# A change to a kernel

A Trainium2 kernel in raw Bass. Each change is traced through the code before it is run; then its result is given, and at the end why.

## The inputs

From the reference program:

~~~python
D_MODEL = 1024
BATCH = 1
SEQ = 256
DEPTH = 2
GRID_W = 64
CTX_LEN = 256
HEAD_DIM = 64
MIX_WIDTH = 1024
N_MOD = 9
FFN_HIDDEN = 2816
NORM_EPS = 1e-6
FOURIER_GROUPS = 4
FOURIER_WIDTH = FOURIER_GROUPS * HEAD_DIM
GLA_HEADS = 6
GLA_DK = 64
GLA_DV = 128
GLA_GATE_RANK = 16
GLA_TAU = 16.0
GLA_CHUNK = 64
CONV_GROUPS = 4
CONV_WIDTH = CONV_GROUPS * HEAD_DIM
CONV_TAPS = 3
DIFF_HEADS = 6
DIFF_DV = 2 * HEAD_DIM
Q_BLOCK = 128
ROPE_THETA = 10000.0
ROPE_AXIS_DIM = HEAD_DIM // 2
N_EVEN = (DEPTH + 1) // 2
N_ODD = DEPTH // 2
EVEN_SPLITS = (FOURIER_WIDTH, GLA_HEADS * GLA_DK, GLA_HEADS * GLA_DK, GLA_HEADS * GLA_DV, GLA_HEADS * GLA_DV, GLA_GATE_RANK, GLA_GATE_RANK)
EVEN_IN = sum(EVEN_SPLITS)
ODD_SPLITS = (CONV_WIDTH, CONV_WIDTH, CONV_WIDTH, DIFF_HEADS * 2 * HEAD_DIM, DIFF_HEADS * 2 * HEAD_DIM, DIFF_HEADS * DIFF_DV)
ODD_IN = sum(ODD_SPLITS)
N_MIXERS = 2
RET_QK_DIM = 256
RET_HEADS = D_MODEL // RET_QK_DIM
RET_V_DIM = 2 * RET_QK_DIM
RET_CHUNK = 128
def setup_inputs(seed=0):
    out = dict(first_inputs(seed))
    for name, value in second_inputs(seed + 1).items():
        if name != "x":
            out[name + "_2"] = value
    return out
def setup_inputs(seed=0):
    import zlib
    import numpy as np
    out = dict(_drawn_inputs(seed))
    spreads = {}
    factors = {'ada_b': 2.928,
     'norm_ffn1': 4.454,
     'norm_ffn2': 4.954,
     'gla_gate_b': 6.765,
     'gla_norm': 5.666,
     'conv_b': 187.438,
     'lambda_q1': 8.0,
     'lambda_k1': 8.0,
     'lambda_q2': 3.47,
     'diff_norm': 25.463,
     'rel_bias_2': 5.267}
    for name, (base, spread) in spreads.items():
        noise = np.random.default_rng([zlib.crc32(name.encode()), seed]).standard_normal(out[name].shape)
        drawn = base * np.exp(spread * noise) if base else spread * noise
        out[name] = jnp.asarray(drawn.astype(out[name].dtype))
    for name, factor in factors.items():
        out[name] = (out[name] * factor).astype(out[name].dtype)
    return out
~~~

## The kernel

This version passes the check below. Parts that the changes do not touch are left out, as marked.

~~~python
import math
from contextlib import ExitStack
import numpy as np
import concourse.bass as bass
from concourse import mybir
P = 128
F32 = mybir.dt.float32
F32R = mybir.dt.float32r
ALU = mybir.AluOpType
ACT = mybir.ActivationFunctionType
AX = mybir.AxisListType.X
D = 1024
KC = D // P
T = 256
TB = T // P
# ... lines 16 to 19 left out
EPS_LN = 1e-5
# ... lines 21 to 42 left out
XN, MID, TEMPS, WORK = 0, 32768, 90496, 106880
# ... lines 44 to 47 left out
        self.name, self.sem, self.step, self.value, self.at = name, sem, step, 0, {}
# ... lines 49 to 51 left out
    def then_inc(self, signal, *events):
        signal.value += signal.step
        for event in events:
            assert self.ins is None or signal.at[event] == signal.value, (signal.name, event)
            assert self.ins is not None or event not in signal.at, (signal.name, event)
            signal.at[event] = signal.value
        if self.ins is not None:
            self.ins.then_inc(signal.sem, signal.step)
# ... lines 60 to 65 left out
    def wait_ge(self, signal, event):
        if self.eng is None:
            return
        n = signal.at[event]
        if n > self.waited.get(signal.name, 0):
            self.eng.wait_ge(signal.sem, n)
            self.waited[signal.name] = n
    def matmul(self, out, lhsT, rhs, start, stop, loose=False):
        return Issued(self.eng and self.eng.matmul(out, lhsT, rhs, start=start, stop=stop, skip_group_check=loose))
    def transpose(self, out, in_):
        return Issued(self.eng and self.eng.transpose(out, in_, self.k.ident[:, :]))
    def activation(self, out, in_, func, scale=1.0, bias=0.0, accum=None):
        if accum is None:
            return Issued(self.eng and self.eng.activation(out, in_, func, bias=bias, scale=scale))
        return Issued(self.eng and self.eng.activation(out, in_, func, bias=bias, scale=scale, accum_out=accum))
    def tensor_tensor(self, out, a, b, op):
        return Issued(self.eng and self.eng.tensor_tensor(out, a, b, op))
# ... lines 83 to 86 left out
    def scalar_tensor_tensor(self, out, a, s, b, op0, op1):
        return Issued(self.eng and self.eng.scalar_tensor_tensor(out, a, s, b, op0, op1))
# ... lines 89 to 100 left out
    def bank(self, name, signal, event, hold=False, of=None):
        if of is not None:
            b = of[self.turns.get(of, 0) % len(of)]
            self.turns[of] = self.turns.get(of, 0) + 1
        else:
            while self.turn in self.holds:
                self.turn = (self.turn + 1) % 8
            b = self.turn
            self.turn = (b + 1) % 8
        if hold:
            self.holds.add(b)
        if b in self.used:
            self.wait_ge(*self.used[b])
        self.used[b] = (signal, event)
        self.k.bank_at[name] = b
        return self.k.psum[b]
# ... lines 117 to 128 left out
        at = (layer * MODS + part) * KC
        return self.mod_t[:, at:at + KC, :]
    def place(self, name, at, shape, dtype=F32):
        key = (name, at)
        if key not in self.placed:
            self.placed[key] = self.nc.alloc_sbuf_tensor_at(name, shape, dtype, offset=self.work + at)
        return self.placed[key]
    def out_of(self, name):
        return self.psum[self.bank_at[name]]
# ... lines 138 to 141 left out
def take(e, name, w, k0, kn, c0, cn, split=True, book=False):
# ... lines 143 to 146 left out
        u.name, u.index, u.kn, u.cn, u.split = name, len(k.stream), kn, cn, split
        u.src = w[k0 * P:(k0 + kn) * P, c0:c0 + cn].rearrange("(k p) c -> p k c", p=P)
# ... lines 149 to 187 left out
def dve_split(e, name, ahead=2):
    k = e.k
    end = min(k.units[name].turn + ahead + 1, len(k.split))
    while e.splits < end:
        u = k.split[e.splits]
        e.wait_ge(k.w_hi, u.index)
        e.tensor_tensor(u.lo_flat, u.raw_flat, u.hi_flat.bitcast(F32), ALU.subtract).then_inc(k.w_lo, u.index)
        e.splits += 1
# ... lines 196 to 202 left out
def project(e, u, c, x, n, bank, ks=range(KC), k0=0, start=True, stop=True):
    for kk in ks:
        wait_operand(e, x, kk)
        last = product3(e, bank[:, 0:n], u.hi[:, kk - k0, c:c + P], u.lo[:, kk - k0, c:c + P], x.hi[:, kk, 0:n],
                        x.lo[:, kk, 0:n], start and kk == ks[0], stop and kk == ks[-1])
    return last
def project_first(e, us, x, n, names, taken, aside={}, order=range(KC)):
# ... lines 210 to 219 left out
    for kk in order[1:]:
        if kk in aside:
            aside[kk](e)
        wait_operand(e, x, kk)
        for i in range(4):
            u, c = us[i // 2], (i % 2) * P
            last = product3(e, banks[i][:, 0:n], u.hi[:, kk, c:c + P], u.lo[:, kk, c:c + P], x.hi[:, kk, 0:n],
# ... lines 227 to 230 left out
def project_rows(e, u, x, tb, bank):
    for kk in range(KC):
        wait_operand(e, x, kk)
        last = product3(e, bank[:, 0:256], x.hi[:, kk, tb * P:(tb + 1) * P], x.lo[:, kk, tb * P:(tb + 1) * P],
# ... lines 235 to 238 left out
        bank = e.bank(names[q], *taken[q])
        project(e, u, q * P, x, n, bank).then_inc(e.k.product, names[q])
    u.last = names[1]
# ... lines 242 to 249 left out
    layer, at = divmod(i, MODS * 4)
    u = take(e, ("ada", i), k.io["ada_w"][layer], 0, KC, at * 256, 256, split=False)
    e.wait_ge(k.scalar, "cs")
    bank = e.bank(("ada", part), k.scalar, ("ada", part), hold=True) if c == 0 else k.out_of(("ada", part))
    for kk in range(KC):
        g = kk % 4
        mm = e.matmul(bank[32 * g:32 * g + 32, 0:256], k.cs[:, kk, 6 - 2 * c:38 - 2 * c], u.raw[:, kk, :], c == 0 and kk < 4,
                      c == 3 and kk >= 4, loose=True)
        if kk >= 4:
            mm.then_inc(k.product, ("ada", i, kk))
    u.last = ("ada", i, KC - 1)
# ... lines 261 to 269 left out
    bank = e.bank(("fold", part), k.vector, ("mod", part))
# ... lines 271 to 273 left out
        mm = e.matmul(bank[:, 8 * j:8 * j + 8], k.ada_rows[:, part % 2, j * P:(j + 1) * P], k.fold[:, :], True, True)
# ... lines 275 to 300 left out
    at = part * KC
# ... lines 302 to 343 left out
    for kk in range(1, KC - 1):
# ... lines 345 to 354 left out
def act_std(e, name, ncol, width, eps, stat, done):
    k = e.k
    e.wait_ge(k.product, done)
    e.activation(k.rs[:, 0:ncol], stat[:, 0:ncol], ACT.Sqrt, scale=1.0 / width,
                 bias=k.eps[:, 0:1] if eps == EPS_RMS else k.eps[:, 1:2]).then_inc(k.scalar, ("std", name))
def dve_diags(e, name, ncol):
    k = e.k
    e.wait_ge(k.scalar, ("std", name))
    e.reciprocal(k.rs2[:, 0:ncol], k.rs[:, 0:ncol]).then_inc(k.vector, ("rstd", name))
# ... lines 364 to 370 left out
def pe_keep_busy(e, n):
    k = e.k
    bank = e.bank("spare", None, None)
    del e.used[k.bank_at["spare"]]
    for _ in range(n):
        e.matmul(bank[:, 0:P], k.ident[:, :], k.ones[:, :], True, True)
def pe_rms_rows(e, nid, n, taken):
    k = e.k
    stat = e.bank(("stat", nid), k.scalar, ("std", nid))
    if e.ada_next >= ADA_STEPS:
        pe_keep_busy(e, 5)
    e.wait_ge(k.pooled, ("sum", nid, KC - 2))
    for tb in range(n // P):
        e.matmul(stat[:, tb:tb + 1], k.acc[:, tb * P:(tb + 1) * P], k.ones[:, 0:1], tb == 0, False, loose=True)
    e.wait_ge(k.scalar, ("square", nid, KC - 1))
    for tb in range(n // P):
        mm = e.matmul(stat[:, tb:tb + 1], k.sq[:, (KC - 1) % 2, tb * P:(tb + 1) * P], k.ones[:, 0:1], False, True, loose=True)
    mm.then_inc(k.product, ("stat", nid))
# ... lines 389 to 397 left out
def act_prenorm(e, nid, n, layer, part, first):
# ... lines 399 to 403 left out
    last = n // T - 1
    for kk in range(KC):
        for c in range(n // T):
            cs = slice(c * T, (c + 1) * T)
            e.wait_ge(k.vector, ("scaled", nid, kk, c))
            ins = e.activation(k.x.hi[:, kk, cs], k.tmp[:, kk % 2, cs], ACT.Identity, bias=k.mod(layer, part)[:, kk, c:c + 1])
            done = [("part", nid, kk, c)] + [(("x", nid), "hi", kk)] * (c == last)
            ins.then_inc(k.scalar, *done)
        if kk == 1:
            act_split(e, first, ahead=1)
def dve_prenorm(e, nid, n, layer, part, gain, first):
# ... lines 415 to 420 left out
    e.scalar_tensor_tensor(k.coef[:, :, :], k.mod(layer, part + 1), 1.0, g, ALU.add, ALU.mult).then_inc(
# ... lines 422 to 425 left out
    def scaled(kk):
# ... lines 427 to 429 left out
        for c in range(n // T):
            cs = slice(c * T, (c + 1) * T)
            done = [("scaled", nid, kk, c)] + [("scaled", nid, kk)] * (c == n // T - 1)
            e.scalar_tensor_tensor(k.tmp[:, kk % 2, cs], k.hT[:, kk, cs], k.coef[:, kk, c:c + 1], rows[:, cs],
                                   ALU.mult, ALU.mult).then_inc(k.vector, *done)
    scaled(0)
    for kk in range(KC):
# ... lines 437 to 448 left out
def dve_gate(e, stage, layer, part, factor):
# ... lines 450 to 452 left out
    e.tensor_scalar(k.gate[:, :, :], k.mod(layer, part), factor, ALU.mult).then_inc(k.vector, ("gate", stage))
def dve_gated(e, stage, half, kk, name, done, n):
    k = e.k
    bank = k.out_of(name)
    e.wait_ge(k.product, done)
    e.wait_ge(k.vector, ("gate", stage))
# ... lines 459 to 462 left out
    ins.then_inc(k.vector, ("h", stage, half, kk))
NORMED_BY = {"c0": 0, "att_out": 1, "c1": 2}
def dve_residual(e, stage, half, kk, name, done, first):
    k = e.k
    bank = k.out_of(name)
    e.wait_ge(k.product, done)
    if half == first:
        if stage in NORMED_BY:
            e.wait_ge(k.pooled, ("normed", NORMED_BY[stage], kk))
        ins = e.scalar_tensor_tensor(k.hT[:, kk, 0:T], k.hT[:, kk, 0:T], ALPHA, bank[:, 0:T], ALU.mult, ALU.add)
    else:
        e.wait_ge(k.vector, ("h", stage, half - 1, kk))
        ins = e.tensor_tensor(k.hT[:, kk, 0:T], k.hT[:, kk, 0:T], bank[:, 0:T], ALU.add)
# ... lines 476 to 483 stand in the diff
                k.pooled, ("total", which, kk))
        else:
            e.tensor_copy(k.acc[:, 0:T], k.hT[:, 0, 0:T]).then_inc(k.pooled, ("total", which, 0))
# ... lines 487 to 490 left out
def out_name(f, half, m):
    return (f, "out", half, m)
def pe_ffn(e, f, w_in, w_out, x, n, between, gate):
    k, e.ada_owed = e.k, True
    for half, (j0, jn) in enumerate(HALVES):
        for j in range(j0, j0 + jn, 2):
            names = [in_name(f, j, base, q) for base in range(2) for q in range(2)]
            taken = [(k.scalar, (f, "silu", j, q)) for q in range(2)] + [(k.vector, (f, "gated", j, q)) for q in range(2)]
# ... lines 499 to 503 left out
            else:
                for base in range(2):
                    u = take(e, (f, "in", j, base), w_in, 0, KC, base * FFN + j * P, 256)
                    pe_pair(e, u, x, n, names[2 * base:2 * base + 2], taken[2 * base:2 * base + 2])
            between(e)
# ... lines 509 to 511 left out
        for c in range(KC // 2):
            names = [out_name(f, half, 2 * c + q) for q in range(2)]
            banks = [e.bank(names[q], k.vector, ("h", f, half, 2 * c + q)) for q in range(2)]
            for part in range(2):
                u = take(e, (f, "out", half, c, part), w_out, j0 + part * hk, hk, c * 256, 256)
                for q in range(2):
                    project(e, u, q * P, hid, n, banks[q], range(part * hk, part * hk + hk), part * hk, part == 0,
# ... lines 519 to 524 stand in the diff
        e.wait_ge(k.product, in_name(f, j, 0, q))
        if j:
            e.wait_ge(k.vector, (f, "gated", j - 2, q))
        e.activation(k.sg[:, q, 0:n], k.out_of(in_name(f, j, 0, q))[:, 0:n], ACT.Silu).then_inc(k.scalar, (f, "silu", j, q))
    def hid_hi(half, j0, j, q):
        hid = hidden(k, (f, half))
        e.wait_ge(k.vector, (f, "gated", j, q))
        if half:
            e.wait_ge(k.product, (out_name(f, 0, KC - 1), 1))
        e.activation(hid.hi[:, j - j0 + q, 0:n], k.tmp[:, q, 0:n], ACT.Copy).then_inc(k.scalar, (hid.tag, "hi", j - j0 + q))
    for half, (j0, jn) in enumerate(HALVES):
        for j in range(j0, j0 + jn, 2):
# ... lines 537 to 544 left out
                act_split(e, (f, "in", j, 1))
                hid_hi(half, j0, j, 0)
                hid_hi(half, j0, j, 1)
            between(e)
# ... lines 549 to 555 stand in the diff
            between(e)
def dve_ffn(e, f, n, between, gate, update):
    k, e.ada_owed = e.k, True
    def gated(half, j0, j, q):
# ... lines 560 to 562 left out
        if j == 0 and f in NORMED_BY:
            e.wait_ge(k.pooled, ("normed", NORMED_BY[f], KC - 1))
# ... lines 565 to 567 left out
        e.tensor_tensor(k.tmp[:, q, 0:n], k.out_of(in_name(f, j, 1, q))[:, 0:n], k.sg[:, q, 0:n], ALU.mult).then_inc(
            k.vector, (f, "gated", j, q))
        e.wait_ge(k.scalar, (hid.tag, "hi", j - j0 + q))
        e.tensor_tensor(hid.lo[:, j - j0 + q, 0:n], k.tmp[:, q, 0:n], hid.hi[:, j - j0 + q, 0:n].bitcast(F32),
                        ALU.subtract).then_inc(k.vector, (hid.tag, "lo", j - j0 + q))
    for half, (j0, jn) in enumerate(HALVES):
        for j in range(j0, j0 + jn, 2):
            dve_split(e, (f, "in", j, 0))
            if j:
                dve_split(e, (f, "in", j, 1))
            gated(half, j0, j, 0)
            gated(half, j0, j, 1)
            between(e)
# ... lines 581 to 586 stand in the diff
            update(e, half, 2 * c + 1, out_name(f, half, 2 * c + 1), (out_name(f, half, 2 * c + 1), 1))
            between(e)
def pe_tiles(e, s, w, cols, x, n, taken, between, aside={}, order=range(KC)):
    names = [(s, c, q) for c in cols for q in range(2)]
    us = [take(e, (s, c), w, 0, KC, c, 256) for c in cols[0:2]]
    project_first(e, us, x, n, names[0:4], [taken(i) for i in range(4)], aside, order)
    between(e)
    for a, c in enumerate(cols[2:], 2):
        u = take(e, (s, c), w, 0, KC, c, 256)
        pe_pair(e, u, x, n, names[2 * a:2 * a + 2], [taken(2 * a), taken(2 * a + 1)])
        between(e)
def over_tiles(e, s, cols, split, out, between):
# ... lines 599 to 607 left out
MIX_COLS = [0, 256, 512, 768]
def pe_mix_out(e, s, w, x, n, between, aside={}):
    e.ada_owed = True
    pe_tiles(e, s, w, MIX_COLS, x, n, lambda i: (e.k.vector, ("h", s, 1, i)), between, aside)
def act_mix_out(e, s, between, after):
    e.ada_owed = True
    over_tiles(e, s, MIX_COLS, act_split, lambda i, name: after(e, 1, i), between)
def dve_mix_out(e, s, between, update):
    e.ada_owed = True
    over_tiles(e, s, MIX_COLS, dve_split, lambda i, name: update(e, 1, i, name, name), between)
def pe_deep_out(e, s, w, x, n):
    k = e.k
    for c in range(KC // 2):
        names = [(s, 256 * c, q) for q in range(2)]
        banks = [e.bank(names[q], k.vector, ("h", s, 1, 2 * c + q)) for q in range(2)]
        for k0 in (0, KC):
            u = take(e, (s, c, k0), w, k0, KC, c * 256, 256)
            for q in range(2):
# ... lines 626 to 675 stand in the diff
        if split:
            e.activation(k.x2.hi[:, kk, 0:T], k.tmp[:, kk % 2, 0:T], ACT.Identity, bias=bias).then_inc(
                k.scalar, (("ln", which), "hi", kk))
        else:
            e.activation(k.hT[:, kk, 0:T], k.tmp[:, kk % 2, 0:T], ACT.Identity, bias=bias).then_inc(
                k.scalar, ("normed", which, kk))
# ... lines 682 to 697 stand in the diff
                e.wait_ge(k.vector, (("ln", which), "lo", kk - 2))
            else:
                e.wait_ge(k.scalar, ("normed", which, kk - 2))
        e.scalar_tensor_tensor(k.tmp[:, kk % 2, 0:T], k.hT[:, kk, 0:T], gain, rows[:, 0:T], ALU.mult, ALU.mult).then_inc(
            k.vector, ("scaled", "ln", which, kk))
        if split:
# ... lines 704 to 715 stand in the diff
    return ap.rearrange("p (a b) -> p a b", b=1)
class Even:
    def __init__(self, k):
# ... lines 719 to 731 left out
        two, last = k.place("gla_att", XN, [P, 2, 2, n]), k.place("gla_st2", XN + 8192, [P, 2, 7, P])
# ... lines 733 to 746 left out
        at = 64 * (par ^ hl)
# ... lines 748 to 750 left out
EVEN_OUT, EVEN_HEADS = (0, 1, 2, 3), (4, 5, 6, 7)
FOURIER = [(c, s) for c in range(2) for s in range(2)]
def sp_even_early(e):
    k = e.k
    t = Even(k)
    e.wait_ge(k.pooled, "gw_zeros")
# ... lines 757 to 773 left out
    bank = e.bank("even_g", k.scalar, "zg")
    project(e, u, 0, x, n, bank).then_inc(k.product, "even_g")
    u.last = "even_g"
    for i, c0 in enumerate(EVEN_ROWS):
        u = take(e, ("even", c0), w, 0, KC, c0, 256)
        for tb in range(4):
            bank = e.bank(("even", c0, tb), k.vector, ("rows", c0, tb))
            project_rows(e, u, x, tb, bank).then_inc(k.product, ("even", c0, tb))
        u.last = ("even", c0, 3)
# ... lines 783 to 803 left out
        bank = e.bank(("gates", m, d), k.vector, ("biased", m, d))
# ... lines 805 to 808 left out
    bank = e.bank(("four_d", c), k.scalar, ("four_y", c))
# ... lines 810 to 813 left out
        for tb in range(2):
# ... lines 815 to 822 left out
def pe_pair_inside(e, t, m):
    k = e.k
    for d in range(2):
        bank = e.bank(("keys", m, d), k.scalar, ("ksn", m, d))
        e.wait_ge(k.vector, ("ks", m, d))
        for tb in range(4):
            mm = e.transpose(bank[:, tb * P:(tb + 1) * P], t.ks[:, m, d, tb * P:(tb + 1) * P])
        mm.then_inc(k.product, ("keys", m, d))
    for d in range(2):
        e.wait_ge(k.pooled, ("kd", m, d))
        e.wait_ge(k.vector, ("qd", m, d))
        banks = [e.bank(("inside", m, d, hl), k.vector, ("min", m, d, hl)) for hl in range(2)]
        for tb in range(4):
# ... lines 836 to 857 left out
        for tb in range(4):
# ... lines 859 to 879 left out
        bank = e.bank(("gla_turn", hd), k.vector, ("gla_y", hd), of=EVEN_HEADS)
        e.wait_ge(k.vector, ("normed", "gla", hd))
        for tb in range(4):
            mm = e.transpose(bank[:, tb * P:(tb + 1) * P], t.turned(hd)[:, tb * P:(tb + 1) * P])
        mm.then_inc(k.product, ("gla_turn", hd))
def pe_even_out(e):
# ... lines 886 to 888 left out
    taken = lambda i: (k.vector, ("h", s, 1, i), False, EVEN_OUT if i < 4 else None)
# ... lines 890 to 979 left out
        for tb in range(4):
# ... lines 981 to 998 left out
        at = c0 - 1024
        for tb in range(4):
# ... lines 1001 to 1150 left out
    bank = e.bank(("rope", tag, i), k.vector, ("rope_sin", tag, i))
# ... lines 1152 to 1183 left out
        self.sq = k.place("df_sq", MID + 48192, [P, P])
# ... lines 1185 to 1192 left out
ODD_OUT, ODD_CHUNKS = (4, 5, 6, 7), (2, 3, 4, 5, 6, 7, 0, 1)
# ... lines 1194 to 1221 left out
        bank = e.bank((s, col, j), k.scalar, ("raw", "odd", i))
        project(e, u, j * P, x, n, bank).then_inc(k.product, (s, col, j))
        u.last = (s, col, j)
# ... lines 1225 to 1228 left out
        c, tb = divmod(b, 4)
# ... lines 1230 to 1232 left out
        bank = e.bank(("odd_v", c, tb), k.vector, ("odd_v", c, tb), of=ODD_V)
# ... lines 1234 to 1257 left out
def pe_odd_out(e):
    k, s = e.k, ("mix", 1)
    e.ada_owed = True
    taken = lambda i: (k.vector, ("h", s, 1, i), False, ODD_OUT if i < 4 else None)
# ... lines 1262 to 1273 left out
    bank = e.bank(("diff_turn", i), k.scalar, ("aT", i), of=ODD_TURN)
    e.wait_ge(k.vector, ("diff_a", i))
    for kb in range(4):
        mm = e.transpose(bank[:, kb * P:(kb + 1) * P], t.e[:, i % t.NS, 0, kb * P:(kb + 1) * P])
# ... lines 1278 to 1281 left out
    g, at = divmod(i, 4)
    bank = e.bank(("diff_o", g), k.vector, ("diff_normed", 4 * g + 3), of=ODD_SUM) if at == 0 else k.out_of(("diff_o", g))
# ... lines 1284 to 1286 left out
        mm = e.matmul(bank[:, at * P:(at + 1) * P], t.aT[:, i % t.NS, kb, :], t.v[:, kb, hd * P:(hd + 1) * P], kb == 0, kb == 3)
# ... lines 1288 to 1290 left out
    bank = e.bank(("diff_f", g), k.vector, (("mix", 1), "lo", 3 + 2 * g), of=ODD_SCORES)
    for i in range(4 * g, 4 * g + 4):
        e.wait_ge(k.vector, ("diff_normed", i))
        mm = e.transpose(bank[:, (i % 4) * P:(i % 4 + 1) * P], t.o[:, i, :])
# ... lines 1295 to 1309 left out
        bank = k.out_of((*name, j))
# ... lines 1311 to 1377 left out
def dve_odd(e):
# ... lines 1379 to 1397 left out
    def spread(g):
# ... lines 1399 to 1404 left out
    def normed(g):
        js = slice(4 * g, 4 * g + 4)
        e.wait_ge(k.scalar, ("diff_std", g))
        e.reciprocal(t.norm[:, 2, js], t.norm[:, 1, js]).then_inc(k.vector, ("diff_rstd", g))
        e.wait_ge(k.vector, ("diff_rstd", g))
        e.tensor_tensor(t.norm[:, 2, js], t.norm[:, 2, js], t.sc[:, js, 6], ALU.mult).then_inc(k.vector, ("diff_scale", g))
        e.wait_ge(k.vector, ("diff_scale", g))
        for i in range(4 * g, 4 * g + 4):
            e.tensor_scalar(t.o[:, i, :], k.out_of(("diff_o", g))[:, (i % 4) * P:(i % 4 + 1) * P], t.norm[:, 2, i:i + 1],
                            ALU.mult).then_inc(k.vector, ("diff_normed", i))
# ... lines 1415 to 1422 left out
        c, tb = divmod(b, 4)
# ... lines 1424 to 1498 left out
class Retention:
# ... lines 1500 to 1510 left out
        self.S = k.place("rt_S", XN + 16384, [P, RET_HEADS, 384])
        self.y = k.place("rt_y", XN + 22528, [P, 2, TB, RET_DV])
        self.sq = k.place("rt_sq", XN + 30720, [P, RET_DV])
        self.out = Operand("ret", k.place("rt_hi", MID, [P, 16, T], F32R), k.place("rt_lo", MID + 32768, [P, 16, T], F32R))
        self.dst = [(self.q if m < 8 else self.k)[:, m % 8, :] for m in range(16)]
    def sums(self, hd, tb=None):
        return self.sc[:, hd, 0, :] if tb is None else self.sc[:, hd, 0, tb:tb + 1]
    def neg_mean(self, hd, tb=None):
        return self.sc[:, hd, 1, :] if tb is None else self.sc[:, hd, 1, tb:tb + 1]
    def spread(self, hd, tb=None):
        return self.sc[:, hd, 2, :] if tb is None else self.sc[:, hd, 2, tb:tb + 1]
    def rstd(self, hd, tb=None):
# ... lines 1523 to 1549 left out
        for tb in range(TB):
            bank = e.bank(("ret_v", c, tb), k.vector, ("ret_v", c, tb))
            project_rows(e, u, x, tb, bank).then_inc(k.product, ("ret_v", c, tb))
        u.last = ("ret_v", c, 1)
# ... lines 1554 to 1567 left out
    bank = e.bank(("ret_s", hd), k.vector, ("ret_S", hd))
    e.wait_ge(k.vector, ("turned", "ret", 15))
    for jb, (i0, i1, at) in enumerate(((0, T, 0), (P, T, T))):
# ... lines 1571 to 1579 left out
    bank = e.bank(("ret_o", hd, 0), k.scalar, ("ret_y", hd, 0))
    e.matmul(bank[:, :], t.S[:, hd, 0:P], t.v[:, 0, vs], True, True).then_inc(k.product, ("ret_o", hd, 0))
    bank = e.bank(("ret_o", hd, 1), k.scalar, ("ret_y", hd, 1))
# ... lines 1583 to 1587 left out
        bank = e.bank(("ret_t", hd, i), k.vector, ("ret_gated", hd, i))
# ... lines 1589 to 1604 left out
        for tb in range(TB):
# ... lines 1606 to 1612 left out
        for tb in range(TB):
# ... lines 1614 to 1618 left out
        e.activation(t.rstd(hd), t.spread(hd), ACT.Sqrt, scale=1.0 / RET_DV, bias=k.eps[:, 1:2]).then_inc(
            k.scalar, ("ret_std", hd))
# ... lines 1621 to 1662 left out
        for tb in range(TB):
# ... lines 1664 to 1689 left out
        for tb in range(TB):
# ... lines 1691 to 1732 left out
        at = (2 if r == 0 else 0) + h
        return self.sc[:, p, at:at + 1]
    def den(self, p, r, h=None):
        at = 6 if r == 0 else 4
        return self.sc[:, p, at:at + 2] if h is None else self.sc[:, p, at + h:at + h + 1]
    def inv(self, p, r, h=None):
        at = 10 if r == 0 else 8
# ... lines 1740 to 1747 left out
    at = 3 * (s // 2) + 2 * (s % 2)
    return ATT_V[at:at + 2 - s % 2] if s < Dilated.PAIRS else []
def sp_bias_tables(e):
    k = e.k
    t = Dilated(k)
    e.wait_ge(k.product, (out_name("c0", 1, KC - 1), 1))
# ... lines 1754 to 1761 left out
def sp_bias_windows(p):
    def issue(e):
# ... lines 1764 to 1766 left out
        e.wait_ge(k.pooled, ("normed", 1, KC - 1))
# ... lines 1768 to 1772 left out
def pe_dilated(e, x):
# ... lines 1774 to 1790 left out
    def values_unit(u):
        j, g = u
        unit = take(e, ("att_v", j, g), w, 0, KC, 6144 + 1024 * g + 256 * j, 256)
        bank = e.bank(("att_v", j, g), k.vector, ("att_v", j, g), of=ATT_SUM)
        for tb in range(TB):
            last = project_rows(e, unit, x, tb, bank[:, 256 * tb:256 * tb + 256])
        last.then_inc(k.product, ("att_v", j, g))
        unit.last = ("att_v", j, g)
    for s in range(t.PAIRS):
# ... lines 1800 to 1808 left out
        if s:
            pe_att_turn1(e, t, s - 1, 2)
        if len(units) > 1:
# ... lines 1812 to 1817 stand in the diff
    def last_but_one(e):
        pe_att_values(e, t, t.PAIRS - 2)
        for r in range(3):
# ... lines 1821 to 1827 stand in the diff
    banks = [[e.bank(("att_s", p, h, i), k.vector, ("att_sum", p, h, i), of=ATT_SCORES) for h in range(2)] for i in range(2)]
    e.wait_ge(k.scalar, ("att", 1, 23))
    for g in range(3):
# ... lines 1831 to 1845 left out
def pe_att_turn1(e, t, p, r):
    k = e.k
    bank = e.bank(("att_t", p, r), k.scalar, ("pT", p, r), of=ATT_TURN)
    for i in range(2):
        h, g = divmod(2 * r + i, 3)
        e.wait_ge(k.pooled, ("att_p", p, 1, h))
# ... lines 1852 to 1854 left out
def pe_att_turn0(e, t, p):
    k = e.k
    for h in range(2):
        bank = e.bank(("att_t", p, 3 + h), k.scalar, ("pT", p, 3 + h), of=ATT_TURN)
        e.wait_ge(k.pooled, ("att_p", p, 0, h))
# ... lines 1860 to 1864 left out
    bank = e.bank(("att_o", p), k.vector, ("att", "lo", p), of=ATT_SUM)
# ... lines 1866 to 1876 left out
def act_dilated(e):
    k = e.k
    t = Dilated(k)
    def out(part):
        def copy(i, name):
# ... lines 1882 to 1884 left out
            e.activation((t.k if part else t.q)[:, i, :], k.out_of(name)[:, 0:T], ACT.Copy).then_inc(
# ... lines 1886 to 1892 left out
    def turned(p, r):
        bank = k.out_of(("att_t", p, r))
# ... lines 1895 to 1897 left out
        if r < 3:
            e.activation(t.pT[:, 2 * r:2 * r + 2, 1:3, :], bank[:, :].rearrange("p (a b c) -> p a b c", a=2, b=2),
                         ACT.Copy).then_inc(k.scalar, ("pT", p, r))
        else:
            at = 3 * (r - 3)
            e.activation(t.pT[:, at:at + 3, 0, :], bank[:, 0:3 * P].rearrange("p (a b) -> p a b", a=3), ACT.Copy).then_inc(
# ... lines 1904 to 1906 left out
    for s in range(t.PAIRS + 2):
# ... lines 1908 to 1914 left out
        if s >= 2:
# ... lines 1916 to 1918 left out
            e.activation(t.out.hi[:, s - 2, :], k.out_of(("att_o", s - 2))[:, 0:T], ACT.Copy).then_inc(
# ... lines 1920 to 1930 left out
def dve_dilated(e):
# ... lines 1932 to 1935 left out
    for g in range(3):
        e.wait_ge(k.product, ("bias_rows", g))
        e.tensor_tensor(t.wide[:, g, :], k.out_of(("bias_rows", g))[0:16, 0:384], t.mk[:, g, :], ALU.add).then_inc(
# ... lines 1939 to 2014 left out
def pe_start(e, x):
# ... lines 2016 to 2022 left out
    stat = e.bank(("stat", 0), k.scalar, ("std", 0))
    e.wait_ge(k.vector, ("first_sum", KC - 1))
    for tb in range(n // P):
        mm = e.matmul(stat[:, tb:tb + 1], k.acc[:, tb * P:(tb + 1) * P], k.ones[:, 0:1], True, True)
# ... lines 2027 to 2030 left out
        bank = e.bank(("start", c), k.scalar, ("start", c))
        e.wait_ge(k.scalar, "cs")
        for at, i in enumerate((4 + c, c)):
# ... lines 2034 to 2042 left out
        bank = e.bank(("start_fold", c), k.vector, ("first_mod", c))
# ... lines 2044 to 2049 left out
    taken = [(k.scalar, ("a0", "silu", 0, q)) for q in range(2)] + [(k.vector, ("a0", "gated", 0, q)) for q in range(2)]
    def products(kk, tiles):
        wait_operand(e, x, kk)
        for i in tiles:
            u, c = us[i // 2], (i % 2) * P
            last = product3(e, banks[i][:, 0:n], u.hi[:, kk, c:c + P], u.lo[:, kk, c:c + P], x.hi[:, kk, 0:n],
# ... lines 2056 to 2075 left out
def act_start(e):
    k, n = e.k, 2 * T
    for kk in range(KC):
# ... lines 2079 to 2086 left out
    for c in range(4):
# ... lines 2088 to 2090 left out
        e.activation(k.ada_rows[:, c % 2, :], k.out_of(("start", c))[:, 0:256], ACT.Copy).then_inc(k.scalar, ("start", c))
        e.wait_ge(k.vector, ("first_mod", c))
        for kk in range(2 * c, 2 * c + 2):
            e.wait_ge(k.vector, ("scaled", 0, kk))
# ... lines 2095 to 2099 left out
def dve_start(e):
    k, n = e.k, 2 * T
    for kk in range(1, KC):
# ... lines 2103 to 2105 left out
        e.tensor_tensor(k.acc[:, 0:n], k.acc[:, 0:n], k.sq[:, kk % 2, 0:n], ALU.add).then_inc(k.vector, ("first_sum", kk))
    dve_diags(e, 0, n // P)
    dve_split(e, START[0], ahead=0)
    dve_split(e, START[1], ahead=0)
# ... lines 2110 to 2117 left out
    for c in range(4):
# ... lines 2119 to 2121 left out
        for part in (1, 0):
            bias = k.small("ada_b", part * KC + 2 * c, part * KC + 2 * c + 2).rearrange("p (k o) -> p k o", o=1)
            e.tensor_tensor(k.mod(0, part)[:, chunks, :], sums[:, :, 1 - part, :], bias.broadcast_to([P, 2, 2]), ALU.add).then_inc(
# ... lines 2125 to 2127 left out
        e.scalar_tensor_tensor(k.coef[:, chunks, :], k.mod(0, 1)[:, chunks, :], 1.0, gain, ALU.add, ALU.mult).then_inc(
# ... lines 2129 to 2132 left out
        for kk in range(2 * c, 2 * c + 2):
# ... lines 2134 to 2140 left out
            ins.then_inc(k.vector, ("scaled", 0, kk))
            low(kk)
    e.ada_next = 8
def pe_program(e):
    k, io = e.k, e.k.io
    e.wait_ge(k.load("ident"), "ident")
    e.wait_ge(k.load("small"), "small")
    e.wait_ge(k.pooled, "one")
# ... lines 2149 to 2174 left out
def act_program(e):
    k = e.k
    e.wait_ge(k.load("small"), "small")
    e.wait_ge(k.pooled, "cs_zeros")
    e.activation(k.cs[:, :, 6:8], k.small("cond").rearrange("p (k c) -> p k c", c=2), ACT.Silu).then_inc(k.scalar, "cs")
    for l, n2 in ((0, 2 * T), (1, T)):
# ... lines 2181 to 2194 left out
        act_mix_out(e, ("mix", l), act_ada_step, after(("mix", l), nid + 2, n2, 1))
        act_prenorm(e, nid + 2, n2, l, 6, (f"b{l}", "in", 0, 0))
        act_ffn(e, f"b{l}", n2, act_ada_step, lambda e: act_ada_until(e, l, 8), after(f"b{l}", nid + 3, n2, 1))
    act_std(e, 6, TB, D, EPS_RMS, k.out_of(("stat", 6)), ("stat", 6))
    for kk in range(KC):
        e.wait_ge(k.vector, ("final_norm", kk))
        e.activation(k.x2.hi[:, kk, :], k.hT[:, kk, 0:T], ACT.Copy).then_inc(k.scalar, (("x", 6), "hi", kk))
    act_retention(e)
    act_deep_out(e, "ret_out")
# ... lines 2204 to 2210 stand in the diff
def dve_program(e):
    k = e.k
    e.wait_ge(k.load("small"), "small")
    e.wait_ge(k.load("ident"), "ident")
    for l, n2 in ((0, 2 * T), (1, T)):
        def gated(stage, n):
            return lambda e, half, kk, name, done: dve_gated(e, stage, half, kk, name, done, n)
# ... lines 2218 to 2228 left out
    dve_diags(e, 6, TB)
    e.wait_ge(k.product, ("row", e.diags - 1))
    for kk in range(KC):
        e.scalar_tensor_tensor(k.hT[:, kk, 0:T], k.hT[:, kk, 0:T], k.small("final_norm", kk, kk + 1),
                               k.out_of(("rows", 6))[:, 0:T], ALU.mult, ALU.mult).then_inc(k.vector, ("final_norm", kk))
        e.wait_ge(k.scalar, (("x", 6), "hi", kk))
        e.tensor_tensor(k.x2.lo[:, kk, :], k.hT[:, kk, 0:T], k.x2.hi[:, kk, :].bitcast(F32), ALU.subtract).then_inc(
            k.vector, (("x", 6), "lo", kk))
    def residual(stage, first):
# ... lines 2238 to 2247 stand in the diff
def pool_program(e):
    k = e.k
    e.memset(k.cs[:, :, :], 0.0).then_inc(k.pooled, "cs_zeros")
    e.memset(k.ones[:, :], 1.0)
    e.memset(k.eps[:, 0:1], EPS_RMS)
    e.memset(k.eps[:, 1:2], EPS_LN)
    e.memset(k.one[:, :], 1.0).then_inc(k.pooled, "one")
# ... lines 2255 to 2264 left out
    e.memset(k.mean, 1.0 / D).then_inc(k.pooled, "mean")
    pool_sum(e, "ret_out", 0)
    for which, stage in ((0, "c0"), (1, "att_out"), (2, "c1")):
        pool_layer_norm(e, which)
# ... lines 2269 to 2274 stand in the diff
    for i in range(4):
        e.dma_start(k.hT[:, 2 * i:2 * i + 2, :], io["hT"][:, 2 * i:2 * i + 2, :]).then_inc(k.load(f"hT{i}"), "hT")
    e.dma_start(k.ident[:, :], io["ident"]).then_inc(k.load("ident"), "ident")
    e.dma_start(k.fold[:, :], io["fold"]).then_inc(k.load("fold"), "fold")
    for i in range(len(k.stream) + 16):
        for at, others in k.others:
# ... lines 2281 to 2284 left out
    for kk in range(0, KC, 2):
        e.wait_ge(k.scalar, ("normed", 3, kk + 1))
        e.dma_start(io["out"][:, kk:kk + 2, :], k.hT[:, kk:kk + 2, 0:T]).then_inc(k.load("out"), ("out", kk))
    e.wait_ge(k.load("out"), ("out", KC - 2))
def build(nc, io):
    with ExitStack() as ctx:
# ... lines 2291 to 2295 left out
        k.nc, k.io, k.new_sem = nc, io, sem
        k.hT, k.small_t, k.ident = sb("hT", [P, KC, 2 * T]), sb("small", [P, SMALL_N]), sb("ident", [P, P])
        k.ones, k.eps, k.one = sb("ones", [P, P]), sb("eps", [P, 2]), sb("one", [P, 1])
        k.cs, k.fold, k.mod_t = sb("cs", [P, KC, 38]), sb("fold", [P, 8]), sb("mod", [P, 2 * MODS * KC, 2])
        k.mean = k.cs[:, :, :].rearrange("p k c -> p (k c)")[:, 0:P]
        k.coef, k.gate, k.rs, k.rs2 = sb("coef", [P, KC, 2]), sb("gate", [P, KC, 2]), sb("rs", [P, 24]), sb("rs2", [P, 24])
# ... lines 2302 to 2305 left out
        assert k.work + WORK <= nc.sbuf_top
        k.placed = {}
        k.psum = [ctx.enter_context(nc.psum_tensor(f"bank{i}", [P, 512], F32)) for i in range(8)]
# ... lines 2309 to 2315 stand in the diff
        k.product = Signal("product", sem("s_product"))
        k.scalar, k.w_hi = Signal("scalar", sem("s_scalar")), Signal("w_hi", sem("s_w_hi"))
        k.vector, k.w_lo = Signal("vector", sem("s_vector")), Signal("w_lo", sem("s_w_lo"))
        k.pooled = Signal("pooled", sem("s_pooled"))
# ... lines 2320 to 2322 left out
        k.stream, k.split, k.units, k.others = [], [], {}, []
# ... lines 2324 to 2454 left out
~~~

## The check

Each version is built for the chip and then run in the instruction-level simulator with its race detector on. The run must end, and the outputs must be finite and agree with the reference within bounds. A version can fail by a data race, a semaphore race, a deadlock, NaN or inf, wrong values, a read of memory that it has not written, or a refusal by the build. The simulator fills memory that was never written with NaN and refuses most reads of bytes that still belong to an earlier tile. The race detector takes semaphore waits and drains, with what follows from them, as order. Queue order serves between TensorE's matmuls and transposes, except in the row-tile case below; on another engine it does not order a compute instruction's write after an earlier compute instruction's read, whatever the distance. It also counts as data races, when nothing orders them, two engines on one PSUM bank and 32-partition quadrant, reads included; two matmuls from different row tiles of one tiling mode into one bank and quadrant; and two Pool instructions in which different Q7 cores both read or both write the same 16 partitions, the cores being counted from each operand's start partition. A wait on an engine's compute instruction covers its earlier compute instructions. Most reads of SBUF or PSUM bytes last written under another tensor's name are refused, padding included.

## Change 1, to the kernel above

~~~diff
--- before.py
+++ after.py
@@ -476,8 +476,10 @@
     ins.then_inc(k.vector, ("h", stage, half, kk))
 def pool_sum(e, stage, which):
     k = e.k
-    for kk in range(KC - 1):
+    for kk in range(KC - 2):
         e.wait_ge(k.vector, ("h", stage, 1, kk))
+        if kk == SHIFT_CHUNKS:
+            e.wait_ge(k.product, ("shift", which))
         if kk:
             e.wait_ge(k.pooled, ("total", which, kk - 1))
             e.tensor_tensor(k.acc[:, 0:T], k.acc[:, 0:T], k.hT[:, kk, 0:T], ALU.add).then_inc(
@@ -519,6 +521,8 @@
                             part == 1).then_inc(k.product, (names[q], part))
                 u.last = (names[1], part)
             between(e)
+            if half and c == 2 and f in LN_STAGES:
+                pe_ln_shift(e, f)
 def act_ffn(e, f, n, between, gate, after):
     k, e.ada_owed = e.k, True
     def silu(j, q):
@@ -549,7 +553,12 @@
         if half == 0:
             gate(e)
         for c in range(KC // 2):
+            norm_next = half and c == 3 and f in LN_STAGES
+            if norm_next:
+                act_ln_shift(e, f)
             act_split(e, (f, "out", half, c, 0))
+            if norm_next:
+                act_ln_squares(e, f)
             act_split(e, (f, "out", half, c, 1))
             after(e, half, 2 * c)
             after(e, half, 2 * c + 1)
@@ -581,6 +590,15 @@
         if half == 0:
             gate(e)
         for c in range(KC // 2):
+            if half and c == 3 and f in LN_STAGES:
+                dve_ln_shifted(e, f)
+                dve_split(e, (f, "out", half, c, 0))
+                dve_ln_six(e, f)
+                for kk in (KC - 2, KC - 1):
+                    update(e, half, kk, out_name(f, half, kk), (out_name(f, half, kk), 1))
+                    dve_ln_last(e, f, kk)
+                dve_split(e, (f, "out", half, c, 1))
+                continue
             dve_split(e, (f, "out", half, c, 0))
             dve_split(e, (f, "out", half, c, 1))
             update(e, half, 2 * c, out_name(f, half, 2 * c), (out_name(f, half, 2 * c), 1))
@@ -626,50 +644,111 @@
                 project(e, u, q * P, x, n, banks[q], range(k0, k0 + KC), k0, k0 == 0, k0 == KC).then_inc(
                     k.product, (names[q], k0))
             u.last = (names[1], k0)
+        if c == 2:
+            pe_ln_shift(e, s)
 def act_deep_out(e, s):
     for c in range(KC // 2):
+        if c == 3:
+            act_ln_shift(e, s)
         act_split(e, (s, c, 0))
+        if c == 3:
+            act_ln_squares(e, s)
         act_split(e, (s, c, KC))
 def dve_deep_out(e, s, update):
     for c in range(KC // 2):
+        if c == 3:
+            dve_ln_shifted(e, s)
         dve_split(e, (s, c, 0))
+        if c == 3:
+            dve_ln_six(e, s)
         dve_split(e, (s, c, KC))
         for q in range(2):
             update(e, 1, 2 * c + q, (s, 256 * c, q), ((s, 256 * c, q), KC))
+            if c == 3:
+                dve_ln_last(e, s, 2 * c + q)
 LN_STAGES = ("ret_out", "c0", "att_out", "c1")
+SHIFT_CHUNKS = 4
+def ln_shifted(k, kk):
+    return k.tmp[:, 1, kk % 2 * T:kk % 2 * T + T]
+def pe_ln_shift(e, stage):
+    k, which = e.k, LN_STAGES.index(stage)
+    bank = e.bank(("shift", which), k.scalar, ("shift", which))
+    e.wait_ge(k.pooled, ("total", which, SHIFT_CHUNKS - 1))
+    e.wait_ge(k.pooled, "mean")
+    e.matmul(bank[:, 0:T], k.mean, k.acc[:, 0:T], True, True).then_inc(k.product, ("shift", which))
+def act_ln_shift(e, stage):
+    k, which = e.k, LN_STAGES.index(stage)
+    e.wait_ge(k.product, ("shift", which))
+    e.activation(k.ln_shift, k.out_of(("shift", which))[:, 0:T], ACT.Copy, scale=KC / SHIFT_CHUNKS).then_inc(
+        k.scalar, ("shift", which))
+def act_ln_squares(e, stage):
+    k, which = e.k, LN_STAGES.index(stage)
+    for kk in range(0, KC - 2, 2):
+        e.wait_ge(k.vector, ("shifted", which, kk + 1))
+        out = k.sq[:, kk // 2, :] if kk < 4 else k.tmp[:, 0, :]
+        e.activation(out, k.tmp[:, kk // 2 % 2, :], ACT.Square).then_inc(k.scalar, ("spread", which, kk + 1))
+def dve_ln_shifted(e, stage):
+    k, which = e.k, LN_STAGES.index(stage)
+    e.wait_ge(k.scalar, ("shift", which))
+    shift = k.ln_shift.rearrange("p (o n) -> p o n", o=1).broadcast_to([P, 2, T])
+    for kk in range(0, KC - 2, 2):
+        if kk == 4:
+            e.wait_ge(k.scalar, ("spread", which, 1))
+        e.wait_ge(k.vector, ("h", stage, 1, kk + 1))
+        e.tensor_tensor(k.tmp[:, kk // 2 % 2, :].rearrange("p (k n) -> p k n", k=2), k.hT[:, kk:kk + 2, 0:T], shift,
+                        ALU.subtract).then_inc(k.vector, ("shifted", which, kk + 1))
+def dve_ln_six(e, stage):
+    k, which = e.k, LN_STAGES.index(stage)
+    for i, more in enumerate((k.sq[:, 1, :], k.tmp[:, 0, :])):
+        e.wait_ge(k.scalar, ("spread", which, 2 * i + 3))
+        if i:
+            e.wait_ge(k.vector, ("four", which))
+        e.tensor_tensor(k.sq[:, 0, :], k.sq[:, 0, :], more, ALU.add).then_inc(k.vector, ("six" if i else "four", which))
+def dve_ln_last(e, stage, kk):
+    k, which = e.k, LN_STAGES.index(stage)
+    if kk == KC - 2:
+        e.wait_ge(k.scalar, ("spread", which, 3))
+    e.wait_ge(k.vector, ("h", stage, 1, kk))
+    e.tensor_tensor(ln_shifted(k, kk), k.hT[:, kk, 0:T], k.ln_shift, ALU.subtract).then_inc(
+        k.vector, ("shifted", which, kk))
 def pe_layer_norm(e, which):
-    k = e.k
-    bank = e.bank(("mean", which), k.vector, ("centred", which, KC - 2))
+    k, stage = e.k, LN_STAGES[which]
+    mean = e.bank(("mean", which), k.scalar, ("mean", which))
     stat = e.bank(("ln_stat", which), k.scalar, ("std", ("ln", which)))
     rows = e.bank(("ln_rows", which), k.vector, ("scaled", "ln", which, KC - 1), hold=True)
-    e.wait_ge(k.pooled, ("total", which, KC - 2))
-    e.wait_ge(k.pooled, "mean")
-    e.matmul(bank[:, 0:T], k.mean, k.acc[:, 0:T], True, False)
-    e.wait_ge(k.vector, ("h", LN_STAGES[which], 1, KC - 1))
-    e.matmul(bank[:, 0:T], k.mean, k.hT[:, KC - 1, 0:T], False, True).then_inc(k.product, ("mean", which))
-    pe_keep_busy(e, 6)
-    for kk in range(0, KC, 2):
+    def column(src, first=False, last=False):
+        for tb in range(TB):
+            mm = e.matmul(stat[:, tb:tb + 1], src[:, tb * P:(tb + 1) * P], k.ones[:, 0:1], first and tb == 0, last, loose=True)
+        return mm
+    e.wait_ge(k.vector, ("six", which))
+    column(k.sq[:, 0, 0:T], first=True)
+    column(k.sq[:, 0, T:2 * T])
+    e.wait_ge(k.pooled, ("total", which, KC - 3))
+    e.matmul(mean[:, 0:T], k.mean, k.acc[:, 0:T], True, False)
+    for kk in (KC - 2, KC - 1):
+        e.wait_ge(k.vector, ("h", stage, 1, kk))
+        mm = e.matmul(mean[:, 0:T], k.mean, k.hT[:, kk, 0:T], False, kk == KC - 1)
+    mm.then_inc(k.product, ("mean", which))
+    for kk in (KC - 2, KC - 1):
         e.wait_ge(k.scalar, ("spread", which, kk))
-        for j in range(2):
-            for tb in range(TB):
-                at = j * T + tb * P
-                mm = e.matmul(stat[:, tb:tb + 1], k.sq[:, kk // 2 % 2, at:at + P], k.ones[:, 0:1], kk + j + tb == 0, kk + j == KC - 1,
-                              loose=True)
-        mm.then_inc(k.product, ("var", which, kk))
-    pe_keep_busy(e, 6)
+        column(ln_shifted(k, kk))
+    e.wait_ge(k.vector, ("off2", which))
+    column(k.ln_off, last=True).then_inc(k.product, ("var", which))
+    pe_keep_busy(e, 4)
     pe_rows(e, TB, [rows[:, tb * P:(tb + 1) * P] for tb in range(TB)])
     if which < 3:
         pe_keep_busy(e, 6)
     e.release(("ln_rows", which))
 def act_layer_norm(e, which, split=True):
     k = e.k
-    for kk in range(0, KC, 2):
-        e.wait_ge(k.vector, ("centred", which, kk))
-        if kk >= 4:
-            e.wait_ge(k.product, ("var", which, kk - 4))
-        e.activation(k.sq[:, kk // 2 % 2, :].rearrange("p (k n) -> p k n", k=2), k.hT[:, kk:kk + 2, 0:T],
-                     ACT.Square).then_inc(k.scalar, ("spread", which, kk))
-    act_std(e, ("ln", which), TB, D, EPS_LN, k.out_of(("ln_stat", which)), ("var", which, KC - 2))
+    for kk in (KC - 2, KC - 1):
+        e.wait_ge(k.vector, ("shifted", which, kk))
+        e.activation(ln_shifted(k, kk), ln_shifted(k, kk), ACT.Square).then_inc(k.scalar, ("spread", which, kk))
+        if kk == KC - 2:
+            e.activation(k.rs[:, 0:1], k.eps[:, 0:1], ACT.Sqrt)
+    e.wait_ge(k.vector, ("off", which))
+    e.activation(k.ln_mean, k.out_of(("mean", which))[:, 0:T], ACT.Copy).then_inc(k.scalar, ("mean", which))
+    act_std(e, ("ln", which), TB, D, EPS_LN, k.out_of(("ln_stat", which)), ("var", which))
     for kk in range(KC):
         bias = k.small("ln_bias", which * KC + kk, which * KC + kk + 1)
         e.wait_ge(k.vector, ("scaled", "ln", which, kk))
@@ -682,16 +761,16 @@
 def dve_layer_norm(e, which, split=True):
     k = e.k
     e.wait_ge(k.product, ("mean", which))
-    mean = k.out_of(("mean", which))[:, 0:T].rearrange("p (o n) -> p o n", o=1).broadcast_to([P, 2, T])
-    for kk in range(0, KC, 2):
-        e.tensor_tensor(k.hT[:, kk:kk + 2, 0:T], k.hT[:, kk:kk + 2, 0:T], mean, ALU.subtract).then_inc(
-            k.vector, ("centred", which, kk))
+    e.tensor_tensor(k.ln_shift, k.out_of(("mean", which))[:, 0:T], k.ln_shift, ALU.subtract).then_inc(k.vector, ("off", which))
+    e.wait_ge(k.vector, ("off", which))
+    e.scalar_tensor_tensor(k.ln_off, k.ln_shift, -D / P, k.ln_shift, ALU.mult, ALU.mult).then_inc(k.vector, ("off2", which))
     dve_diags(e, ("ln", which), TB)
     e.wait_ge(k.product, ("row", e.diags - 1))
     rows = k.out_of(("ln_rows", which))
     for kk in range(KC):
         gain = k.small("ln_gain", which * KC + kk, which * KC + kk + 1)
         bias = k.small("ln_bias", which * KC + kk, which * KC + kk + 1)
+        e.wait_ge(k.pooled, ("centred", which, kk))
         if kk >= 2:
             if split:
                 e.wait_ge(k.pooled, ("normed", which, kk - 2))
@@ -704,12 +783,22 @@
             e.wait_ge(k.scalar, (("ln", which), "hi", kk))
             e.scalar_tensor_tensor(k.x2.lo[:, kk, 0:T], k.tmp[:, kk % 2, 0:T], bias, k.x2.hi[:, kk, 0:T].bitcast(F32),
                                    ALU.add, ALU.subtract).then_inc(k.vector, (("ln", which), "lo", kk))
-def pool_layer_norm(e, which):
-    k = e.k
-    for kk in range(KC):
+def pool_layer_norm(e, which, split=True):
+    k = e.k
+    def normed(kk):
         e.wait_ge(k.vector, ("scaled", "ln", which, kk))
         e.tensor_scalar(k.hT[:, kk, 0:T], k.tmp[:, kk % 2, 0:T], k.small("ln_bias", which * KC + kk, which * KC + kk + 1),
                         ALU.add).then_inc(k.pooled, ("normed", which, kk))
+    e.wait_ge(k.scalar, ("mean", which))
+    e.wait_ge(k.vector, ("shifted", which, KC - 1))
+    for kk in range(KC):
+        if split and kk >= 3:
+            normed(kk - 3)
+        e.tensor_tensor(k.hT[:, kk, 0:T], k.hT[:, kk, 0:T], k.ln_mean, ALU.subtract).then_inc(
+            k.pooled, ("centred", which, kk))
+    if split:
+        for kk in range(KC - 3, KC):
+            normed(kk)
 def by_chunk(ap):
     return ap.rearrange("p (c i) -> p c i", i=GLA_CHUNK)
 def columns(ap):
@@ -1812,6 +1901,13 @@
             values_unit(units[1])
         if s:
             pe_att_turn0(e, t, s - 1)
+def after_third(act):
+    calls = []
+    def between(e):
+        calls.append(1)
+        if len(calls) == 2:
+            act(e, "att_out")
+    return between
 def pe_att_out(e):
     k = e.k
     t = Dilated(k)
@@ -1821,7 +1917,7 @@
             pe_att_turn1(e, t, t.PAIRS - 1, r)
         pe_att_turn0(e, t, t.PAIRS - 1)
     taken = lambda i: (k.vector, ("h", "att_out", 1, i), False, ATT_SCORES if i < 4 else None)
-    pe_tiles(e, "att_out", k.io["attn_w_out"], MIX_COLS, t.out, T, taken, lambda e: None,
+    pe_tiles(e, "att_out", k.io["attn_w_out"], MIX_COLS, t.out, T, taken, after_third(pe_ln_shift),
              {5: last_but_one, 6: lambda e: pe_att_values(e, t, t.PAIRS - 1)})
 def pe_att_scores1(e, t, p):
     k = e.k
@@ -2204,7 +2300,8 @@
     for l in range(2):
         if l:
             act_dilated(e)
-            act_mix_out(e, "att_out", lambda e: None, lambda e, half, kk: None)
+            act_mix_out(e, "att_out", after_third(act_ln_shift), lambda e, half, kk: None)
+            act_ln_squares(e, "att_out")
         act_layer_norm(e, 2 * l)
         act_ffn(e, f"c{l}", T, lambda e: None, lambda e: None, lambda e, half, kk: None)
         act_layer_norm(e, 2 * l + 1, split=l == 0)
@@ -2238,10 +2335,16 @@
         return lambda e, half, kk, name, done: dve_residual(e, stage, half, kk, name, done, first)
     dve_retention(e)
     dve_deep_out(e, "ret_out", residual("ret_out", 1))
+    def att_residual(e, half, kk, name, done):
+        residual("att_out", 1)(e, half, kk, name, done)
+        if kk == KC - 2:
+            dve_ln_six(e, "att_out")
+        if kk >= KC - 2:
+            dve_ln_last(e, "att_out", kk)
     for l in range(2):
         if l:
             dve_dilated(e)
-            dve_mix_out(e, "att_out", lambda e: None, residual("att_out", 1))
+            dve_mix_out(e, "att_out", after_third(dve_ln_shifted), att_residual)
         dve_layer_norm(e, 2 * l)
         dve_ffn(e, f"c{l}", T, lambda e: None, lambda e: None, residual(f"c{l}", 0))
         dve_layer_norm(e, 2 * l + 1, split=l == 0)
@@ -2269,6 +2372,7 @@
         if which == 1:
             pool_dilated(e)
         pool_sum(e, stage, which + 1)
+    pool_layer_norm(e, 3, split=False)
 def sp_program(e):
     k, io = e.k, e.k.io
     e.dma_start(k.small_t[:, :], io["small"]).then_inc(k.load("small"), "small")
@@ -2309,7 +2413,9 @@
         k.acc = k.place("acc", TEMPS, [P, 2 * T])
         k.sq = k.place("sq", TEMPS + 2048, [P, 2, 2 * T])
         k.tmp = k.place("tmp", TEMPS + 6144, [P, 2, 2 * T])
-        k.sg = k.sq2 = k.place("sg", TEMPS + 10240, [P, 2, 2 * T])
+        k.sg = k.place("sg", TEMPS + 10240, [P, 2, 2 * T])
+        k.ln_shift, k.ln_mean = (k.sg[:, 0, i * T:i * T + T] for i in range(2))
+        k.ln_off = k.sg[:, 1, 0:T]
         k.ada_rows = k.place("ada_rows", TEMPS + 14336, [P, 2, 256])
         k.x2 = Operand(None, k.place("x2_hi", XN, [P, KC, T], F32R), k.place("x2_lo", XN + 8192, [P, KC, T], F32R))
         k.x = Operand(None, k.place("x_hi", XN, [P, KC, 2 * T], F32R), k.place("x_lo", XN + 16384, [P, KC, 2 * T], F32R))
~~~

### Trace

1. Hunks in order.
   - `pool_sum`: six chunks instead of seven; at kk 4 a wait on `("shift", which)`; touches `acc`.
   - `pe_ffn`/`act_ffn`/`dve_ffn`: shift, squares and residual work placed around c == 2 and c == 3 of half 1.
   - Deep-out functions: the same for `ret_out`.
   - New helpers: `tmp` rows 0 and 1, `sq` rows 0 and 1, `ln_shift`, bank `("shift", which)`, events `shift`, `shifted`, `spread`, `four`, `six`.
   - `pe_layer_norm`: variance from columns of `sq`, `tmp[:, 1]`, `ln_off`; new release event of the mean bank.
   - `act_layer_norm`: squares of chunks 6 and 7, a dummy Sqrt into `rs`, a mean copy.
   - `dve_layer_norm`: `off` and `off2` replace the centring.
   - `pool_layer_norm`: centring moves to Pool, interleaved with `normed`.
   - `after_third`, `att_residual`: the same for `att_out`.
   - Last: a fourth Pool norm; `ln_shift` = `sg[:, 0, 0:256]`, `ln_mean` = `sg[:, 0, 256:512]`, `ln_off` = `sg[:, 1, 0:256]`; alias `sq2` gone.

2. `pool_sum` on `acc`. Trips 0 to 3 give total 0..3. PE reads `acc` in the shift matmul after `("total", which, 3)`. Trip 4 overwrites `acc` after product `("shift", which)`, so the read is finished. Trip 5 gives total 5, and PE waits for `("total", which, KC - 3)`, which is 5. Indices agree.

3. Arithmetic. `mean` holds 1/1024; the shift bank holds the sum of four chunks over 1024, and the scale 8/4 = 2 makes it the mean of 512 values. `ln_off` is -8·d·d on each of 128 partitions, so its column sum is -1024·d². Adding the eight chunks' shifted squares gives D times the variance. The six early chunks come as `sq[:, 0]`, both halves; chunks 6 and 7 from `tmp[:, 1]`. No chunk is missing. The stat accumulation starts only with `first and tb == 0`. Column 1 then finds its bit clear and overwrites, which the PSUM page of the Trainium skill gives for a matmul without `first_mm`.

4. Does `dve_ln_shifted` overrun ACT? kk 0 writes `tmp[:, 0]`, kk 2 writes `tmp[:, 1]`, kk 4 writes `tmp[:, 0]` after `("spread", which, 1)`, ACT's finished read. ACT squares 4 and 5 in place. DVE six reads `tmp[:, 0]` after spread 5; `sq[:, 0]` is read again only after `four`. `dve_ln_last` at kk 6 writes `tmp[:, 1, 0:256]` after `("spread", which, 3)`. Closed by those waits. In the ffn the first write to `tmp` follows an own wait on `("h", stage, 1, 1)`, which covers the earlier `hid.lo` reads.

5. Does the ffn deadlock at c == 3? `update` for chunk 6 needs product part 1, which needs `w_lo` of unit (3, 1), while `dve_split(..., c, 1)` comes after both updates. `dve_split` at (3, 0) runs to `turn + ahead + 1` with ahead 2, so unit (3, 1) is already split. No cycle. DVE waiting on spread 1 before split (3, 0) needs ACT's split (3, 0) first. PE's work on c == 2 and c == 3 was fed by the split at (2, 1), which reaches (3, 1), so it is not held by that.

6. Does the ACT write of `ln_shift` race with readers of `sg`? It waits on shift, which follows total 3, then h 3, an instruction after the last `gated` on DVE. Closed for the ffn stages. How `Dilated` places its buffers near `sg` is in lines left out.

7. Dummy Sqrt into `rs[:, 0:1]`, then `act_std` writes `rs[:, 0:2]`. The dummy precedes spread 7 on ACT; PE waits for spread 7 before `var`, and ACT waits for `var`. Ordered. The mean bank is read by DVE, then by ACT after `off`, so no two engines meet on it.

8. Who reads `ln_shift` before `dve_layer_norm` overwrites it? The write is `e.tensor_tensor(k.ln_shift, ...("mean", which)..., k.ln_shift, ALU.subtract)`, whose only wait in front is `e.wait_ge(k.product, ("mean", which))`. The earlier reader is `dve_ln_last(7)`: `e.tensor_tensor(ln_shifted(k, kk), k.hT[:, kk, 0:T], k.ln_shift, ALU.subtract)`, which increments `("shifted", which, 7)`.

9. What does product `("mean", which)` cover? PE waits before it for `six`, total 5, h 6 and h 7. On DVE the order is h 6, `ln_last(6)`, h 7, `ln_last(7)`. h 7 covers `ln_last(6)` but stands before `ln_last(7)`. PE waits for `("spread", which, 7)`, which would cover `ln_last(7)`, only after the mean increment. Total 5 stands on h 5. So nothing in the chain includes `ln_last(7)`.

10. Could another DVE wait in between cover it? In `dve_deep_out` the loop ends with `dve_ln_last(e, s, 7)`, and `dve_layer_norm` starts directly. In the ffn a `dve_split` for (3, 1) follows, waiting on `w_hi`; ACT issues its matching split before it waits for shifted 7, so that wait gives nothing either. In `att_residual` the last call is again `dve_ln_last` at kk 7, and later split calls are not shown to wait on it. For `ret_out` the path is fully printed: read of `ln_shift` by DVE, then a write of it by DVE, with only queue order between. The check counts no such order outside TensorE.

11. Is the pattern deliberate elsewhere? `dve_layer_norm` waits on `("ln", which), "lo", kk - 2` before rewriting `tmp`, an own-engine wait for an earlier read. Pool waits on `("shifted", which, KC - 1)` before it writes `hT`, which closes the read of `hT` by `ln_last(7)` but not that of `ln_shift`. The DVE side has no counterpart.

12. Remaining: Pool and DVE. Pool trip 3 does `normed(0)`, then centred 3; scaled 2 needs centred 2 and normed 0; scaled 3 needs normed 1, in Pool trip 4, which needs only scaled 1. It proceeds. Silu in the next ffn writes `sg[:, q, 0:256]`; `ln_mean` at 256:512 is untouched, and `ln_off` was read before `var`.

13. Weighing: the numbers, the deadlock suspicions and the PSUM use close. One certain gap stands on every schedule: the DVE read of `ln_shift` for chunk 7 and the DVE rewrite of it with no covering wait, met first in the `ret_out` norm. The expected result is a data race on `sg[:, 0, 0:256]`.

Verdict before the run: it fails with a data race (chance of passing: 8 in 100).

### Result

The version passed the check. It also gave the right result on a Trainium2 chip.

## Why change 1 passed

A near version failed with a data race:

~~~text
PsumBankConflict: PSUM bank conflict (core 0): Activation READ(bank6) and the earlier DVE READ(bank6) both use PSUM bank 6, partitions 0-31, and nothing orders them: the earlier instruction is DVE instruction #1190 and engine Activation is only synchronized with DVE instructions through #1189.
Prior Instruction I-24695 : DVE TensorTensor wait:S[s_product]>=940 out=[dt.float32@sg_52_set:[[1024, 128], [1, 256]]] in=[dt.float32@bank6_set:[[512, 128], [1, 256]], dt.float32@sg_52_set:[[1024, 128], [1, 256]]] op=AluOpType.subtract  update:S[s_vector]++1
[cut]
~~~

From that version to this one:

~~~diff
--- before.py
+++ after.py
@@ -714,5 +714,5 @@
 def pe_layer_norm(e, which):
     k, stage = e.k, LN_STAGES[which]
-    mean = e.bank(("mean", which), k.vector, ("scaled", "ln", which, 0))
+    mean = e.bank(("mean", which), k.scalar, ("mean", which))
     stat = e.bank(("ln_stat", which), k.scalar, ("std", ("ln", which)))
     rows = e.bank(("ln_rows", which), k.vector, ("scaled", "ln", which, KC - 1), hold=True)
@@ -747,5 +747,5 @@
         if kk == KC - 2:
             e.activation(k.rs[:, 0:1], k.eps[:, 0:1], ACT.Sqrt)
-    e.wait_ge(k.product, ("mean", which))
+    e.wait_ge(k.vector, ("off", which))
     e.activation(k.ln_mean, k.out_of(("mean", which))[:, 0:T], ACT.Copy).then_inc(k.scalar, ("mean", which))
     act_std(e, ("ln", which), TB, D, EPS_LN, k.out_of(("ln_stat", which)), ("var", which))
~~~

The mean bank has two readers on different engines. DVE reads it in `e.tensor_tensor(k.ln_shift, k.out_of(("mean", which))[:, 0:T], k.ln_shift, ALU.subtract)`, and ACT copies it to `k.ln_mean`. ACT's `e.wait_ge(k.vector, ("off", which))` lets the copy start only after DVE's read completes.

The near version waited there on product `("mean", which)`. That shows the matmuls finished and says nothing about DVE's read of the bank. The message names the pair: an Activation read of bank6, and DVE instruction #1190, which waits `s_product` >= 940 and writes `sg_52_set`. ACT was synchronized only through #1189, which is likely `dve_ln_last` for chunk 7, because ACT had waited on its `("shifted", which, 7)`.

The rule that two engines on one bank and quadrant conflict, reads included, comes from the check and the message. The PSUM page agrees: it measures ScalarE read with VectorE read as a collision with mostly wrong data. The near version on a chip: not run.

The same wait also makes scalar `("mean", which)` a sound release event, since it follows both reads. Pool waits on that event before centring `hT`, so DVE's `off` and PE's reads of chunks 6 and 7 lie behind it.

The trace in hindsight. Step 13 went wrong. Steps 8 to 10 found a real pair: the chunk 7 read in `e.tensor_tensor(ln_shifted(k, kk), k.hT[:, kk, 0:T], k.ln_shift, ALU.subtract)` and the rewrite by `off`. Their reading that product `("mean", which)` does not include the chunk 7 instruction stands on the printed lines. Step 13 then took the check's sentence on writes after earlier reads as a certain report.

The runs contradict that. The near version has the same two DVE lines, and its report concerns bank 6 at the later ACT read, not `sg`; this version passes and gives the right result on a chip. Nothing printed says what exempts the pair. One printed fact separates it from a plain overwrite: `off` reads `k.ln_shift` itself and rewrites it in place. That this is the reason is likely at most.

Step 7 had the true risk and its closing wait right, and step 13 rightly counted the PSUM use as closed. The other steps' counts hold.

To carry over. When a PSUM result gains a second reader on another engine, check that one reader waits on the other's completion and not only on the matmul. Do not call a same-engine in-place rewrite after a read a certain race on the general rule alone.
